# A change to a kernel

A Trainium2 kernel in raw Bass. Each change is traced through the code before it is run; then its result is given, and at the end why.

## The inputs

From the reference program:

~~~python
D_MODEL = 1024
BATCH = 1
SEQ = 512
DEPTH = 1
DEC_BATCH = 8
DEC_SEQ = 4
PAST_LEN = 1024
PAGE_SIZE = 128
NSA_HEADS = 8
NSA_KV = 2
HEAD_DIM = 64
NSA_GROUP = NSA_HEADS // NSA_KV
NSA_W = NSA_HEADS * HEAD_DIM
CMP_STRIDE = 16
CMP_LEN = 2 * CMP_STRIDE
CMP_HID = 128
SEL_BLK = 64
SEL_TOPK = 16
WINDOW = 512
Q_BLOCK = 64
ROPE_THETA = 500000.0
ROPE_DIM = HEAD_DIM // 4
HG_HEADS = 4
HG_DK = 128
HG_DV = 128
HG_W = HG_HEADS * HG_DV
HG_CHUNK = 32
MIX_W = NSA_W + HG_W
MEM_LEN = 256
CA_HEADS = 4
CA_HD = D_MODEL // CA_HEADS
FFN_HID = -(-8 * D_MODEL // (3 * 256)) * 256
IN_SIZES = [NSA_W, 3 * NSA_HEADS] + [NSA_KV * HEAD_DIM] * 6 + [HG_W] * 4
N_IN = sum(IN_SIZES)
EPS = 1e-6
FORCE_SCORE = 1e4
NEG = -1e30
kernel_name = "hymba_nsa_hgrn2_decoder_step"
~~~

The reference program's inputs, by name, type and shape:

~~~text
x_prompt: float32 [1, 512, 1024]
x_sample: float32 [8, 4, 1024]
cache_cmp_k: float32 [1, 80, 128, 2, 64]
cache_cmp_v: float32 [1, 80, 128, 2, 64]
cache_sel_k: float32 [1, 80, 128, 2, 64]
cache_sel_v: float32 [1, 80, 128, 2, 64]
cache_win_k: float32 [1, 8, 512, 2, 64]
cache_win_v: float32 [1, 8, 512, 2, 64]
state_hgrn: float32 [1, 8, 4, 128, 128]
cache_mem_k: float32 [1, 8, 256, 4, 256]
cache_mem_v: float32 [1, 8, 256, 4, 256]
page_table: int32 [8, 8]
mem_prompt: float32 [1, 256, 1024]
norm_mix: float32 [1, 1024]
w_in: float32 [1, 1024, 3352]
cmp_pe_k: float32 [1, 32, 64]
cmp_w1_k: float32 [1, 2048, 128]
cmp_w2_k: float32 [1, 128, 64]
cmp_pe_v: float32 [1, 32, 64]
cmp_w1_v: float32 [1, 2048, 128]
cmp_w2_v: float32 [1, 128, 64]
nsa_out_norm: float32 [1, 512]
hg_lb_logits: float32 [2, 512]
hg_out_norm: float32 [1, 512]
w_out: float32 [1, 1024, 1024]
norm_ca: float32 [1, 1024]
norm_mem: float32 [1, 1024]
ca_wq: float32 [1, 1024, 1024]
ca_wk: float32 [1, 1024, 1024]
ca_wv: float32 [1, 1024, 1024]
ca_wo: float32 [1, 1024, 1024]
norm_ffn: float32 [1, 1024]
ffn_w_gate: float32 [1, 1024, 2816]
ffn_w_up: float32 [1, 1024, 2816]
ffn_w_down: float32 [1, 2816, 1024]
final_norm: float32 [1024]
~~~

## The kernel

This version passes the check below. Parts that the changes do not touch are left out, as marked.

~~~python
from contextlib import ExitStack
import numpy as np
import concourse.bass as bass
from concourse import mybir
F32 = mybir.dt.float32
F32R = mybir.dt.float32r
I32 = mybir.dt.int32
ALU = mybir.AluOpType
ACT = mybir.ActivationFunctionType
AX = mybir.AxisListType.X
P = 128
DM = 1024
KT = DM // P
SEQ = 512
DB, DS = 8, 4
NSMP = DB * DS
TOK = SEQ + NSMP
# ... lines 18 to 22 left out
NH, NG, HD = 8, 2, 64
NR = NH // NG
GW = NG * HD
# ... lines 26 to 28 left out
WIN = 512
CHID = 128
HH, HK = 4, 128
# ... lines 32 to 51 left out
def constants():
    f = np.float32
    rows = np.arange(P)
# ... lines 55 to 105 left out
def plan():
    ring, last, chunks = [], {}, []
    splits, free, signalled = [], [], [0]
# ... lines 109 to 214 left out
    for m in range(HH):
        if m % 2 == 0:
            chunk("hg", m // 2)
        item("hg", m)
        half("hg", m // 2, m % 2, key=("hg", m))
# ... lines 220 to 292 left out
    hold = [("rs",)] + [("h",) + x for x in CGROUPS] + [("o", i) for i in range(QT)]
    for rd in range(2):
        hold += [("Ss", rd), ("PV", rd)]
    hold += [("As",), ("Sq",), ("osum",)] + [("rows", h) for h in range(HH)]
# ... lines 297 to 307 left out
def build(nc, a, out, cat):
    ring, hold, chunk_last, chunks, splits, split_free, raws, units = plan()
    ctx = ExitStack()
    with ctx:
        sems = {}
        def sem(name):
            if name not in sems:
                sems[name] = ctx.enter_context(nc.semaphore(name))
            return sems[name]
# ... lines 317 to 321 left out
        HOLD = ctx.enter_context(nc.psum_tensor("hold", [P, 1024], F32))
        psum_full = sem("psum_full")
        psum_free = [sem(f"psum_free{k}") for k in range(3)]
        hold_full, hold_free = sem("hold_full"), sem("hold_free")
# ... lines 326 to 354 left out
        top["hg"] = top["nsa"]
# ... lines 356 to 364 left out
        RAW = take("nsa", RAWS * 1024).rearrange("p (s n) -> p s n", s=RAWS)
# ... lines 366 to 383 left out
        XKP = take("nsa", 4 * 3 * 64, T0 + 5120)
# ... lines 385 to 396 left out
        hi = take("hg", 5 * 512).rearrange("p (t n) -> p t n", t=5)
        T = [None] * 8
        for L, n in ((2, TOK // 4), (7, SEQ // 128)):
            T[L] = take("hg", HH * n).rearrange("p (h n) -> p h n", h=HH)
        hsc = take("hg", TOK)
        kl_at = top["hg"]
        kltok = A[:, kl_at:kl_at + HH * 640].rearrange("p (h c n) -> p h c n", h=HH, c=5)
        for L, n in ((1, TOK // 2), (3, SEQ // 8), (4, SEQ // 16), (5, SEQ // 32), (6, SEQ // 64)):
            T[L] = take("hg", HH * n).rearrange("p (h n) -> p h n", h=HH)
        take("hg", 2 * TOK)
        assert top["hg"] >= kl_at + HH * 640
        hK, hQ, hF, hG = [take("hg", HH * TOK).rearrange("p (h t) -> p h t", h=HH) for _ in range(4)]
        T[0] = hF
        forget = [kT[:, 0, :], kT[:, 1, :], kcT.rearrange("p b n -> p (b n)")[:, 0:TOK], hK[:, 3, :]]
        AP_ = take("hg", HH * SEQ).rearrange("p (h t) -> p h t", h=HH)
        AS_ = take("hg", HH * NSMP).rearrange("p (h t) -> p h t", h=HH)
        Sst = take("hg", HH * QT * HK).rearrange("p (h c n) -> p h c n", h=HH, c=QT)
        S0 = take("hg", HH * 1024).rearrange("p (h n) -> p h n", h=HH)
        SQN = take("hg", 2 * 1024)
        Vbd = SQN.rearrange("p (s n) -> p s n", s=2)
        SQO = A[:, ARENA - 132:ARENA - 4]
        assert top["hg"] <= ARENA - 132
        osmp, orow = hsc[0:NSMP, 0:NSAW], SQN[0:NSMP, 3 * SEQ:4 * SEQ]
        mem_at = 2 * 2560 + HH * (TOK // 2 + TOK // 4 + SEQ // 8 * 2 - SEQ // 128) + 3 * TOK + 2 * HH * TOK
# ... lines 421 to 447 left out
        OPH, OPL = [rounded(n, base[over], KT * TOK).rearrange("p (k t) -> p k t", k=KT)
                    for n, over in (("operand_hi", "h_norm"), ("operand_lo", "mix"))]
        RXH, RXL = [rounded(n, base["arena"] + 4 * (raw_at + x * KT * TOK), KT * TOK).rearrange("p (k t) -> p k t", k=KT)
# ... lines 451 to 453 left out
        raw_pairs, norm_pairs = [rounded(n, base["arena"] + 4 * at, 2 * NSMP * KT).rearrange(
            "p (k x t) -> p k x t", k=KT, x=2) for n, at in (("raw_pairs", pairs_at), ("norm_pairs", pairs_at + 512))]
# ... lines 456 to 499 left out
        def tile_of(T, tt):
            at, n = (tt * P, P) if tt < QT else (SEQ, NSMP)
# ... lines 502 to 533 left out
        BY_ROWS, KH = ("cmp", "sel", "win", "q0", "q1", "hi0", "hi1", "wk", "wv"), KT // 2
        def split_view(name):
            w, s, c = wsl(name[:-1])
            if name[0] in BY_ROWS:
                w = w[:, :].rearrange("p (k n) -> p k n", k=KT)
                return w[:, name[-1] * KH:(name[-1] + 1) * KH], KH, 256, s, c
# ... lines 540 to 553 left out
        class SplitsLo:
            def __init__(self, e, ops, first):
                self.e, self.ops, self.x = e, ops, first
            def upto(self, x):
                while self.x <= x:
                    w, kk, cols, _, _ = split_view(list(splits)[self.x])
                    self.e.wait_ge(sem("weights_hi"), self.x + 1)
                    self.ops.tensor_tensor(half_of(WL, self.x, kk, cols), w,
                                           half_of(WH, self.x, kk, cols).bitcast(F32), ALU.subtract).then_inc(
                                               sem("weights_lo"), 1)
                    self.x += 1
        DVE_SPLITS = splits[("q1", 1)]
        WK, WQ = splits[("wk", 0, 0)], splits[("wq", 0, 0)]
        def full(e, key):
            e.wait_ge(psum_full, ring[key] + 1)
        def evac(e, key):
            e.wait_ge(psum_free[ring[key] % 3], ring[key] // 3 + 1)
# ... lines 571 to 581 left out
        def _(pe):
# ... lines 583 to 592 left out
            def token_tiles(tt):
                return (tt * P, P) if tt < QT else (SEQ, NSMP)
# ... lines 595 to 605 left out
            def token_major(name, keys):
                ps = [None, None]
                raw = name in ("cmp", "sel")
                rows, pairs = ((RXH, RXL), raw_pairs) if raw else ((OPH, OPL), norm_pairs)
                for m in range(2):
                    x = splits[(name, m)]
                    pe.wait_ge(sem("weights_lo"), x + 1)
                    if name == "win":
                        pe.wait_ge(sem("normed"), (m + 1) * KH)
                    w = [half_of(T, x, KH, 256) for T in (WH, WL)]
                    if m == 0:
                        ps[0] = open_item(keys[0])
                    for tt in range(QT):
                        if name == "cmp" and m == 0:
                            pe.wait_ge(sem("raw_lo"), TILES.index(tt) + 1)
                        for k in range(KH):
                            for i, (pw, px) in enumerate(passes):
                                last = mm(ps[0][:, tt * 256:(tt + 1) * 256],
                                          rows[px][:, m * KH + k, tt * P:(tt + 1) * P], w[pw][:, k, :],
                                          start=(m == 0 and k == 0 and i == 0 and tt % 2 == 0),
                                          stop=(m == 1 and k == KH - 1 and i == 2), skip_group_check=True)
                    if m == 1:
# ... lines 628 to 634 stand in the diff
                           start=(row == 0), stop=(row == KT - 1), skip_group_check=True)
                        last = mm(ps[1][0:NSMP, 0:256], pairs[:, row, 0, :], w[1][:, k, :], start=False,
                                  stop=(row == KT - 1), skip_group_check=True)
                    last.then_inc(psum_full if m else sem("half_used"), 1)
                    if name == "cmp" and m == 1:
                        scales_and_gains()
            def scales_and_gains():
                pe.wait_ge(sem("vec_in"), 16 * 10)
# ... lines 643 to 648 left out
                last.then_inc(hold_full, 1)
            def nothing(k):
                pass
            def split_product(name, ps, rows, xh, xl, ready, first, final, cols=P):
                x = splits[name]
                pe.wait_ge(sem("weights_lo"), x + 1)
                for i, k in enumerate(rows):
                    ready(k)
                    for p, (pw, px) in enumerate(passes):
                        for hf in range(2):
                            last = mm(ps[0:cols, hf * 512:hf * 512 + HALF],
                                      half_of((WH, WL)[pw], x, KT, cols)[:, i, :],
                                      (xh, xl)[px][:, k, hf * HALF:(hf + 1) * HALF],
                                      start=(first and i == 0 and p == 0), stop=(final and i == len(rows) - 1 and p == 2))
                return last
            def feature_major(c, n, ready=nothing):
                for m in range(2):
                    ps = open_item((c, 2 * n + m))
                    split_product((c, n, m), ps, range(KT), OPH, OPL, ready if m == 0 else nothing,
                                  True, True).then_inc(psum_full, 1)
            def normed(n):
                return lambda k: pe.wait_ge(sem("normed"), 8 * n + k + 1)
# ... lines 671 to 679 left out
            def cmp_transpose(kv, n):
                s, c = raw_count(("c", kv, n))
                pe.wait_ge(s, c)
                raw = RAW[:, raw_slot(("c", kv, n)), :]
                rows = P if n < 8 else SEQ // 8
                ps = open_item(("xk", kv, n))
                for j in range(8):
                    last = tr(ps[:, j * rows:(j + 1) * rows], raw[0:rows, j * GW:(j + 1) * GW],
                              ident[0:rows, 0:rows])
# ... lines 689 to 695 left out
            for name in ("cmp", "sel", "win"):
                token_major(name, [(name, "p"), (name, "s")])
            cached_tile(0)
            split_product(("gate", 0), open_item(("gate", "p")), range(KT), OPH, OPL, nothing, True, True,
# ... lines 700 to 718 left out
            def cmp_hidden_steps(x):
# ... lines 720 to 732 left out
                for k in range(16):
                    half, e, m = k // 8, k // 4 % 2, k % 4
                    last = mm(o, w[:, k, :], v[:, m, e, :, half:half + nb], start=(k == 0), stop=(k == 15))
                    if k == 15:
                        last.then_inc(hold_full, 1)
# ... lines 738 to 808 left out
            def score(n):
                i, r, s = units[n]
                ps = open_item(("S", n))
                for g in range(NG):
                    rows = slice(g * HD, (g + 1) * HD)
                    last = mm(ps[:, g * 512:g * 512 + (i + 1) * P], qrT[rows, r, i * P:(i + 1) * P],
                              kT[rows, s, 0:(i + 1) * P], start=True, stop=True)
# ... lines 816 to 825 left out
            def weigh(n):
# ... lines 827 to 844 left out
                if r == NR - 1 and s:
                    last.then_inc(hold_full, 1)
# ... lines 847 to 852 left out
            def sample_compressed():
# ... lines 854 to 857 left out
                for rd in range(2):
# ... lines 859 to 862 left out
                    for s in range(2):
                        at = rd * P + 64 + 32 * s
                        last = mm(ps[:, at:at + 32], qd[1], kT[:, s, SEQ:TOK], start=True, stop=True)
# ... lines 866 to 929 left out
            def selected_scores(rd):
# ... lines 931 to 933 left out
                for c in range(2):
                    for b in range(4):
                        rows = slice(32 * b, 32 * b + 32)
                        last = mm(HOLD[rows, c * 512:(c + 1) * 512], qbd[:, 1, rd * P + 32 * b:rd * P + 32 * b + 32],
                                  XK[b][:, c * 512:(c + 1) * 512], start=True, stop=True)
                last.then_inc(hold_full, 1)
# ... lines 940 to 980 left out
            def window_values(rd):
# ... lines 982 to 991 left out
                last.then_inc(hold_full, 1)
            def forget_product(h):
                ps, x = open_item(("hf", h)), splits[("hf", h // 2, h % 2)]
                pe.wait_ge(sem("weights_lo"), x + 1)
                for k in range(KT):
                    for i, (pw, px) in enumerate(passes):
                        for hf in range(2):
                            last = mm(ps[:, hf * 512:hf * 512 + HALF], half_of((WH, WL)[pw], x)[:, k, :],
                                      (OPH, OPL)[px][:, k, hf * HALF:(hf + 1) * HALF],
# ... lines 1001 to 1039 left out
            mm(ps[:, 0:SEQ], ones[:, :], SQN[:, 0:SEQ], start=True, stop=True).then_inc(psum_full, 1)
# ... lines 1041 to 1050 left out
            def level_scores(L):
# ... lines 1052 to 1057 left out
                if LEVELS[L] < DS:
# ... lines 1059 to 1061 left out
                    for h in range(HH):
                        at = SMP_AT[L] + h * ns
                        last = mm(HOLD[0:NSMP, at:at + ns], hK[:, h, SEQ:TOK], past(hQ[:, h, SEQ:TOK], L),
                                  start=True, stop=True)
                    if L == 2:
                        last.then_inc(hold_full, 1)
                nq = P // 2 if L else P
                for part in range(1 if L else 2):
                    ps = open_item(("A", L) if L else ("A", 0, part))
                    for x in range(HH if L else 2):
                        h = x if L else 2 * part + x
                        for c in range(QT):
                            cs, at = slice(c * P, (c + 1) * P), (x * QT + c) * nq
                            last = mm(ps[:, at:at + nq], hK[:, h, cs], past(hQ[:, h, cs], L), start=True, stop=True)
                    last.then_inc(psum_full, 1)
            def values_product(n):
                name = f"hi{n}"
                ps = open_item((name, "p"))
                for m in range(2):
                    x = splits[(name, m)]
                    pe.wait_ge(sem("weights_lo"), x + 1)
                    w = [half_of(T_, x, KH, 256) for T_ in (WH, WL)]
                    for tt in range(QT):
                        for k in range(KH):
                            for i, (pw, px) in enumerate(passes):
                                last = mm(ps[:, tt * 256:(tt + 1) * 256],
                                          (OPH, OPL)[px][:, m * KH + k, tt * P:(tt + 1) * P], w[pw][:, k, :],
                                          start=(m == 0 and k == 0 and i == 0 and tt % 2 == 0),
                                          stop=(m == 1 and k == KH - 1 and i == 2), skip_group_check=True)
                            if m == 0 and tt == 0 and k == 0:
                                last.then_inc(psum_full, 1)
                            if m == 1 and tt == QT - 1 and k == KH - 1:
# ... lines 1094 to 1097 left out
                    for k in range(KH):
                        for i, (pw, px) in enumerate(passes):
                            last = mm(values_smp(n), (OPH, OPL)[px][:, m * KH + k, SEQ:TOK], w[pw][:, k, :],
                                      start=(m == 0 and k == 0 and i == 0),
                                      stop=(m == 1 and k == KH - 1 and i == 2), skip_group_check=True)
                        if k == KH - 1:
# ... lines 1104 to 1134 left out
            def state_queries():
# ... lines 1136 to 1142 left out
                last.then_inc(hold_full, 1)
# ... lines 1144 to 1155 left out
            def hg_output(h):
                hs = slice(h * HK, (h + 1) * HK)
                ps = open_item(("o", h))
                pe.wait_ge(sem("scores_done"), 1)
# ... lines 1160 to 1169 left out
            def hg_sum(h):
# ... lines 1171 to 1177 left out
                if h == HH - 1:
                    last.then_inc(hold_full, 1)
            def rows_of_norm(h):
# ... lines 1181 to 1185 left out
                last.then_inc(hold_full, 1)
            def sample_state(h):
# ... lines 1188 to 1192 left out
                last.then_inc(hold_full, 1)
# ... lines 1194 to 1274 left out
            def keys_t(x):
                for u in range(2):
                    ps = open_item(("cx", x, u))
                    for q in range(2):
                        raw, s, c = cross_in("k", 2 * (2 * u + q) + x // 4)
# ... lines 1280 to 1286 left out
            def sample_scores(x):
# ... lines 1288 to 1298 left out
                last.then_inc(hold_full if x == 7 else sem("cross_keys_used"), 1)
# ... lines 1300 to 1364 left out
            def sample_values(odd):
# ... lines 1366 to 1368 left out
                for hf in range(2):
# ... lines 1370 to 1375 left out
                    if odd == 1:
                        last.then_inc(sem("cross_values_used") if hf == 0 else hold_full, 1)
# ... lines 1378 to 1400 left out
            def crossed_late(k):
                pe.wait_ge(sem("crossed"), KT + (KH + k // 2 + 1 if k < KH else CH + k + 1))
# ... lines 1403 to 1420 left out
            for k in range(KT):
# ... lines 1422 to 1429 left out
                normed(2)(k)
                for i, (pw, px) in enumerate(passes):
                    for hf in range(2):
                        last = mm(ps[:, hf * 512:hf * 512 + HALF], half_of((WH, WL)[pw], x)[:, k, :],
                                  (OPH, OPL)[px][:, k, hf * HALF:(hf + 1) * HALF],
                                  start=(k == 0 and i == 0), stop=(k == KT - 1 and i == 2), skip_group_check=True)
            last.then_inc(psum_full, 1)
            split_product(("ffg", 0, 1), open_item(("ffg", 1)), range(KT), OPH, OPL, nothing, True, True).then_inc(
# ... lines 1438 to 1457 left out
            def final_rows(ps, tt, rows):
                at, n = token_tiles(tt)
                for k in rows:
# ... lines 1461 to 1488 left out
        def _(act):
# ... lines 1490 to 1492 left out
            def sigmoid(x, done):
                step(fn(x, x, ACT.Ln, bias=1.0))
                fn(x, x, EXP, scale=-1.0).then_inc(done, 1)
# ... lines 1496 to 1505 left out
            def split_to(x):
                while split_next[0] <= x:
                    y = split_next[0]
                    w, kk, cols, loaded, c = split_view(list(splits)[y])
                    act.wait_ge(loaded, c)
                    split_slot_free(act, y)
                    fn(half_of(WH, y, kk, cols), w, COPY).then_inc(sem("weights_hi"), 1)
                    split_next[0] += 1
# ... lines 1514 to 1516 left out
            for i, tt in enumerate(TILES):
# ... lines 1518 to 1520 left out
                if i == 1:
                    split_to(0)
            split_to(1)
# ... lines 1524 to 1528 left out
            split_to(3)
            act.wait_ge(hold_full, hold[("rs",)] + 1)
            step(fn(GV[:, V_MIX + KT:], HOLD[:, 640 + V_MIX + KT:640 + ROWV], COPY))
            fn(RSTD[:, :], HOLD[:, 0:TOK], COPY).then_inc(hold_free, 1)
            def normed_hi(rows):
                for k in rows:
                    act.wait_ge(sem("x_normed"), k + 1)
                    fn(OPH[:, k, :], xnorm[:, k % 2, :], COPY).then_inc(sem("normed_hi"), 1)
            act.wait_ge(sem("x_rstd"), 1)
            act.wait_ge(sem("cleared"), 5)
            def sample_low(key, n, **scaled):
                full(act, key)
                if n >= 2:
                    evac(act, (("cmp", "sel", "win")[n - 2], "s"))
                fn(SLO[:, n % 2, :], slot(key)[NSMP:2 * NSMP, 0:256], COPY, **scaled).then_inc(sem("sample_low"), 1)
            def cmp_rows(x, j):
                kv, g4 = CGROUPS[x]
                rows = P if g4 < 2 else SEQ // 8
                key = ("xk", kv, group_tiles(kv, g4)[j])
                full(act, key)
                if g4 < 2:
                    dst = block_rows(x).rearrange("p (m e b g s) -> p b g m e s", m=4, e=2, b=4, g=NG)[:, j]
                else:
                    dst = block_rows(x).rearrange("p (m e g s) -> p g m e s", m=4, e=2, g=3)
                from_ = slot(key)[:, 0:8 * rows].rearrange("p (m a s e) -> p a m e s", m=4, a=2, e=2)
                for g in range(NG):
                    for e in range(2):
                        ins = fn(dst[e * HD:(e + 1) * HD, g], from_[g * HD:(g + 1) * HD, e], COPY)
# ... lines 1557 to 1560 left out
            for name, dst in (("cmp", None), ("sel", 0), ("win", 1)):
                kp, ks_ = (name, "p"), (name, "s")
                x = splits[(name, 0)]
                split_to(x + 2)
                if dst != 0:
                    full(act, kp)
                if dst is None:
# ... lines 1568 to 1573 left out
                    split_to(x + 3)
                    sample_low(ks_, 0, scale=rs5[0:NSMP, QT:QT + 1])
                    normed_hi(range(KH))
                elif dst == 0:
                    normed_hi(range(KH, KT))
                    split_to(x + 3)
                    full(act, kp)
                    for tt in range(QT):
                        step(fn(ksw[:, tt, dst, :], p4(slot(kp))[:, tt, 0:GW], COPY, scale=rs5[:, tt:tt + 1]))
                        ins = fn(vtok[:, tt, dst, :], p4(slot(kp))[:, tt, GW:256], COPY, scale=rs5[:, tt:tt + 1])
# ... lines 1584 to 1587 left out
                    split_to(x + 3)
                    sample_low(ks_, 1, scale=rs5[0:NSMP, QT:QT + 1])
                else:
                    step(fn(ksw[:, 0:QT, dst, :], p4(slot(kp))[:, :, 0:GW], COPY))
                    fn(vtok[:, 0:QT, dst, :], p4(slot(kp))[:, :, GW:256], COPY).then_inc(freed(kp), 1)
                    split_to(x + 3)
                    sample_low(ks_, 1 + dst)
            cmp_rows(0, 0)
            copy_out(("gate", "p"), two(gateT[0:24, :]), halves(slot(("gate", "p")))[0:24])
            split_to(splits[("q0", 1)])
            for n in range(2):
                kp, ks_ = (f"q{n}", "p"), (f"q{n}", "s")
                q4 = qtok.rearrange("p t (r g d) -> p t r g d", r=NR, g=NG)
                if n == 0:
                    split_to(splits[("q1", 0)])
                copy_out(kp, q4[:, 0:QT, :, n, :], p4(slot(kp)).rearrange("p t (r d) -> p t r d", r=NR))
                if n == 0:
                    split_to(splits[("q1", 1)])
# ... lines 1606 to 1624 left out
            def gelu_exp(x):
# ... lines 1626 to 1628 left out
                sigmoid(HT[:, 0:w], sem("gelu_sigmoid"))
# ... lines 1630 to 1681 left out
            for n in range(len(units)):
# ... lines 1683 to 1690 left out
                if n in (2, 3):
                    split_to(splits[("hf", 0, n - 2)])
# ... lines 1693 to 1720 left out
            def keys_in(kind, rd, x):
                if kind == "skT" and rd:
                    act.wait_ge(psum_full, ring[("Sw", 0)] + 1)
                elif kind == "wkT":
                    act.wait_ge(hold_full, hold[("Ss", rd)] + 1)
# ... lines 1726 to 1733 left out
            def forget_sigmoid(h):
                split_to(splits[("hf", 0, 0)] + h + 2)
                evac(act, ("hf", h))
                sigmoid(forget[h], sem("forget_sigmoid"))
# ... lines 1738 to 1755 left out
            fn(SQN.rearrange("p (r t) -> p r t", r=NR), ONT[:, :, 0:SEQ], ACT.Square).then_inc(sem("nsa_squares"), 1)
# ... lines 1757 to 1762 left out
            rsqrt(RSTD[:, 0:SEQ], MEAN[:, 0:SEQ])
            act.wait_ge(sem("smp_o_in"), 16)
            fn(XKB[0:NSMP, 0:NSAW], osmp, ACT.Square, accum_out=ss[0:NSMP, QT:QT + 1]).then_inc(sem("smp_squares"), 1)
            for h in range(HH):
                copy_out(("hq", h), two(hQ[:, h, :]), halves(slot(("hq", h))))
                if h < 2:
                    split_to(splits[("hq", 0, 0)] + h + 2)
# ... lines 1770 to 1772 left out
            split_to(splits[("hi0", 1)])
            for n in range(2):
                kp = (f"hi{n}", "p")
                cs = slice(n * 256, (n + 1) * 256)
                x = splits[(f"hi{n}", 0)]
                split_to(x + 2)
                act.wait_ge(sem("values_full"), n + 1)
                fn(hi[:, 0:QT, cs], p4(slot(kp)), COPY).then_inc(freed(kp), 1)
                split_to(x + 3)
# ... lines 1782 to 1784 left out
            def mixed_hi(k):
                fn(OPH[:, k, :], MX[:, k, :] if k >= 4 else ONT[:, k, :], COPY).then_inc(sem("mixed_hi"), 1)
            def keys_to_rows(h):
                key = ("klT", h)
                full(act, key)
                step(fn(kltok[:, h, 0:QT, :], slot(key)[:, 0:512].rearrange("p (c n) -> p c n", c=4), COPY))
                fn(kltok[0:NSMP, h, QT, :], slot(key)[0:NSMP, 512:640], COPY).then_inc(freed(key), 1)
            for h in range(HH):
                key = ("hg", h)
# ... lines 1794 to 1800 stand in the diff
                if h == HH - 1:
# ... lines 1802 to 1809 stand in the diff
            def out_squares(h):
                key = ("o", h)
                full(act, key)
                fn(hK[:, h, :], slot(key)[:, 0:TOK], ACT.Square).then_inc(sem("o_squares"), 1)
            for h in range(HH):
                out_squares(h)
                if h == 2:
                    act.wait_ge(sem("mem_in"), 16)
                    for m in range(2):
# ... lines 1819 to 1823 left out
            for h in range(HH):
                act.wait_ge(hold_free, hold[("rows", h)] + 1)
                mixed_hi(4 + h)
            for k in range(KT):
                if k % 4 == 0:
                    split_to(splits[("wout", 1, k // 4)])
# ... lines 1830 to 1835 left out
            split_to(WK + 3)
            mem_out("wk", 0)
            split_to(WK + 4)
            rsqrt(RSTD[:, :], MEAN[:, :])
            split_to(WK + 5)
            mem_out("wk", 1)
            full(act, ("wout", KT - 1))
            for k in range(KT):
                evac(act, ("wout", k))
                fn(OPH[:, k, :], X[:, k, :], COPY, scale=GV[:, V_CA + k:V_CA + k + 1]).then_inc(sem("normed_hi"), 1)
                split_to(WK + 6 + k)
# ... lines 1847 to 1853 left out
            split_to(WK + 15)
            mem_out("wv", 2)
            split_to(WQ + 1)
# ... lines 1857 to 1860 left out
            for n in range(KT):
                split_to(splits[("wq", 0, 0)] + n + 2)
# ... lines 1863 to 1918 left out
            for k in range(KT):
                fn(CRH[:, k, HALF:SEQ], MX[:, k, HALF:SEQ], COPY).then_inc(sem("crossed_hi"), 1)
            key = ("csO",)
            full(act, key)
            for h in range(CH):
                fn(CRH[:, 2 * h:2 * h + 2, SEQ:TOK].rearrange("p k (b t) -> p k b t", b=DB), cross_rows(slot(key), h),
# ... lines 1925 to 1927 left out
            for k in range(KT):
                if k < KT - 1:
                    split_to(splits[("wo", 0, 0)] + k + 2)
                evac(act, ("wo", k))
                fn(OPH[:, k, :], X[:, k, :], COPY, scale=GV[:, V_FFN + k:V_FFN + k + 1]).then_inc(sem("normed_hi"), 1)
            split_to(splits[("ffg", 0, 1)])
# ... lines 1934 to 1937 left out
            for n in range(FT // 2):
                for m in range(2):
                    j = 2 * n + m
                    split_to(F0 + 4 * n + m + 2)
                    act.wait_ge(sem("gate_in"), j + 1)
                    step(fn(fsig[:, m, :], ftmp[:, m, :], EXP, scale=-1.0))
                    sigmoid(fsig[:, m, :], sem("gate_sig"))
                for m in range(2):
                    j = 2 * n + m
                    split_to(F0 + 4 * n + m + 4)
                    act.wait_ge(sem("hidden_raw"), j + 1)
                    fn(HIDH[:, j, :], htmp, COPY).then_inc(sem("hidden_hi"), 1)
            split_to(len(splits) - 1)
# ... lines 1951 to 1958 left out
        def _(dve):
# ... lines 1960 to 1979 left out
            def inverse_rms(key, n, width, scratch, beside=None):
# ... lines 1981 to 1987 left out
                if beside:
                    beside.upto(WK + 4)
                refine(RSTD[:, 0:n], MEAN[:, 0:n], scratch)
                if beside:
                    beside.upto(WK + 5)
            def gained_lo(n, k):
                dve.wait_ge(sem("normed_hi"), KT * n + k + 1)
                g = GV[:, gain_at[n] + k:gain_at[n] + k + 1]
                stt(OPL[:, k, :], X[:, k, :], g, OPH[:, k, :].bitcast(F32), ALU.mult, ALU.subtract).then_inc(
                    sem("normed"), 1)
# ... lines 1998 to 2009 left out
            lo = SplitsLo(dve, v, 0)
# ... lines 2011 to 2016 left out
            for i, tt in enumerate(TILES):
# ... lines 2018 to 2022 left out
                if i == 2:
                    raw_low(0)
                    raw_low(1)
                    lo.upto(0)
# ... lines 2027 to 2029 left out
            lo.upto(1)
# ... lines 2031 to 2037 left out
            lo.upto(3)
# ... lines 2039 to 2042 left out
            def normed_rows(first, end):
                for k in range(first, end + 1):
                    if k < end:
                        if k > 1:
                            dve.wait_ge(sem("normed"), k - 1)
                        stt(xnorm[:, k % 2, :], X[:, k, :], GV[:, V_MIX + k:V_MIX + k + 1], RSTD[:, :], ALU.mult,
                            ALU.mult).then_inc(sem("x_normed"), 1)
                    if k > first:
                        dve.wait_ge(sem("normed_hi"), k)
                        tt_(OPL[:, k - 1, :], xnorm[:, (k - 1) % 2, :], OPH[:, k - 1, :].bitcast(F32),
                            ALU.subtract).then_inc(sem("normed"), 1)
# ... lines 2054 to 2073 left out
            normed_rows(0, KH)
            lo.upto(splits[("win", 0)])
            normed_rows(KH, KT)
            for n, name in ((1, "sel"), (2, "win")):
                lo.upto(splits[("win", 1)] if n == 1 else splits[("q0", 0)])
# ... lines 2079 to 2081 left out
            for s in ("sel", "win"):
# ... lines 2083 to 2085 left out
            def cmp_rows(x, j):
# ... lines 2087 to 2089 left out
                dst = block_rows(x).rearrange("p (m e b g s) -> p b g m e s", m=4, e=2, b=4, g=NG)[:, j]
                from_ = slot(key)[:, :].rearrange("p (m a s e) -> p a m e s", m=4, a=2, e=2)
                for g in range(NG):
                    for e in range(2):
                        ins = cp(dst[e * HD:(e + 1) * HD, g], from_[g * HD:(g + 1) * HD, e])
# ... lines 2095 to 2099 left out
            lo.upto(splits[("q0", 1)])
            lo.upto(splits[("q1", 0)])
# ... lines 2102 to 2108 left out
            lo.upto(DVE_SPLITS)
# ... lines 2110 to 2113 left out
            def pe_column(kv):
# ... lines 2115 to 2117 left out
                else:
                    dve.wait_ge(hold_full, hold[("h", 0, 2)] + 1)
                src = GV[:, V_PEK + 16 * kv:V_PEK + 16 * kv + 16].rearrange("p (h e m) -> p h e m", h=2, e=2)
                dst = XKP.rearrange("p (m e a s) -> p a s e m", m=4, e=2, a=3)[:, 2, 0:2]
                for half in range(2):
                    ins = cp(dst[:, half], src[:, half])
# ... lines 2124 to 2132 left out
            def gelu_in_steps(n):
# ... lines 2134 to 2136 left out
                dve.wait_ge(hold_full, hold[("h", kv, g4)] + 1)
                if n == 2:
                    full(dve, ("kvc", 0, 0))
                if n in (0, 3):
                    dve.wait_ge(hold_full, hold[("h", kv, 2)] + 1)
# ... lines 2142 to 2167 left out
            for rot in range(2):
# ... lines 2169 to 2171 left out
                for g in range(NG):
                    for r in range(NR):
                        gs = slice(g * HD, (g + 1) * HD)
                        o = qbd[gs, rot, :].rearrange("p (b g r t) -> p b g r t", b=DB, g=NG, r=NR)[:, :, g, r, :]
                        step(cp(o, src[gs, r, SEQ:TOK].rearrange("p (b t) -> p b t", b=DB)))
# ... lines 2177 to 2227 left out
            def rows_out(i):
                dve.wait_ge(hold_full, hold[("o", i)] + 1)
# ... lines 2230 to 2291 left out
            def sample_scores(rd):
                step(cp(sS[:, 1024:1056], fresh[rd][:, 0:32]))
                step(cp(wS[:, 512:544], fresh[rd][:, 32:64]))
                dve.wait_ge(hold_full, hold[("Ss", rd)] + 1)
# ... lines 2296 to 2312 left out
            def sample_mixed(rd):
# ... lines 2314 to 2320 left out
                dve.wait_ge(hold_full, hold[("PV", rd)] + 1)
# ... lines 2322 to 2345 left out
            tt_(SQN[:, 0:SEQ], SQN[:, 0:SEQ], SQN[:, SEQ:2 * SEQ], ALU.add).then_inc(sem("nsa_sum"), 1)
# ... lines 2347 to 2353 left out
            for h in range(HH):
# ... lines 2355 to 2358 left out
                if h == 0:
                    inverse_rms(("nsum",), SEQ, NSAW, SQN[:, 1024:1024 + SEQ])
                    for r in range(NR):
                        step(stt(ONT[:, r, 0:SEQ], ONT[:, r, 0:SEQ], GV[:, V_NSA + r:V_NSA + r + 1], RSTD[:, 0:SEQ],
                                 ALU.mult, ALU.mult))
                    dve.wait_ge(sem("smp_squares"), 1)
                    tl = slice(QT, QT + 1)
# ... lines 2366 to 2373 left out
            tt_(ONT[:, :, SEQ:TOK], slot(key)[:, 0:NR * NSMP].rearrange("p (r t) -> p r t", r=NR),
# ... lines 2375 to 2379 left out
            def spans(L):
                bl = LEVELS[L]
                n = TOK if bl < DS else SEQ
# ... lines 2383 to 2413 left out
            def take_sample_scores():
                dve.wait_ge(hold_full, hold[("As",)] + 1)
# ... lines 2416 to 2431 left out
            def out_gate(h):
                G = hG[:, h, :]
                dve.wait_ge(sem("gate_sigmoid"), h + 1)
# ... lines 2435 to 2445 left out
            dve.sem_inc(sem("scores_done"), 1)
            out_gate(0)
            out_gate(1)
            dve.wait_ge(hold_full, hold[("Sq",)] + 1)
# ... lines 2450 to 2452 left out
            dve.wait_ge(hold_free, hold[("Sq",)] + 1)
            dve.sem_inc(sem("state_queries"), 1)
            def mixed_lo(k):
                dve.wait_ge(sem("mixed_hi"), k + 1)
                tt_(OPL[:, k, :], MX[:, k, :] if k >= 4 else ONT[:, k, :], OPH[:, k, :].bitcast(F32),
# ... lines 2458 to 2473 left out
            def out_taken(h):
                key = ("o", h)
                dve.wait_ge(sem("o_squares"), h + 1)
                stt(MX[:, 4 + h, :], slot(key)[:, 0:TOK], GV[:, V_HG + h:V_HG + h + 1], hG[:, h, :], ALU.mult,
# ... lines 2478 to 2487 left out
            def out_scaled(h):
                dve.wait_ge(hold_full, hold[("rows", h)] + 1)
                tt_(two(MX[:, 4 + h, :]), two(MX[:, 4 + h, :]), halves(HOLD), ALU.mult).then_inc(hold_free, 1)
            def state_new(h):
                dve.wait_ge(hold_full, hold[("dSs", h)] + 1)
                dve.wait_ge(sem("state_scaled"), h + 1)
# ... lines 2494 to 2504 left out
            dve.wait_ge(hold_full, hold[("osum",)] + 1)
# ... lines 2506 to 2531 left out
            def residual(name, n_norm, after=None):
                for m in range(KT):
# ... lines 2534 to 2550 left out
                    if name == "wout" and m == 6:
                        dve.wait_ge(sem("weights_lo"), WK)
                        mem_lo.upto(WK)
            mem_lo = SplitsLo(dve, v, WK)
            residual("wout", 1)
            mem_lo.upto(WK + 3)
            inverse_rms(("sum", 1), TOK, DM, SQ[1][:, 0, :], mem_lo)
            for k in range(KT):
                gained_lo(1, k)
                mem_lo.upto(WK + 6 + k)
            mem_lo.upto(WQ - 1)
# ... lines 2562 to 2568 left out
            def cross_max(i):
                key = ("cS", i)
                full(dve, key)
                x = slice(4 * (i % 2), 4 * (i % 2) + 4)
# ... lines 2573 to 2576 left out
            def cross_scaled(i):
                x = slice(4 * (i % 2), 4 * (i % 2) + 4)
# ... lines 2579 to 2583 left out
            for n in range(KT):
# ... lines 2585 to 2593 left out
                for b2 in range(2):
                    at = 16 * b2 + 4 * (n // 2)
                    step(cp(qbc[:, n, b2::2, at:at + DS],
                            QC[:, n, SEQ:TOK].rearrange("p (b t) -> p b t", b=DB)[:, b2::2, :]))
# ... lines 2598 to 2612 left out
            dve.wait_ge(hold_full, hold[("cS",)] + 1)
# ... lines 2614 to 2619 left out
            def crossed_lo(rows, cs=slice(HALF, SEQ)):
                for k in rows:
# ... lines 2622 to 2626 left out
            crossed_lo(EARLY, slice(0, HALF))
# ... lines 2628 to 2630 left out
            dve.wait_ge(hold_full, hold[("cO",)] + 1)
# ... lines 2632 to 2634 left out
            for h in range(CH):
                dve.wait_ge(sem("crossed_hi"), 2 * KT + h // 2 * 2 + 2)
                pair = [T_[:, 2 * h:2 * h + 2, SEQ:TOK].rearrange("p k (b t) -> p k b t", b=DB) for T_ in (CRL, CRH)]
                ins = tt_(pair[0], cross_rows(slot(key), h), pair[1].bitcast(F32), ALU.subtract)
                ins.then_inc(sem("crossed"), 1)
            dve.wait_ge(sem("crossed"), KT + KH + CH)
# ... lines 2641 to 2685 left out
        def _(pool):
# ... lines 2687 to 2690 left out
            gathered = [0]
            def gather(count):
                for name in gather_list[gathered[0]:gathered[0] + count]:
                    raw_free(pool, name)
                    if name[0] == "c":
                        src, b = a["cache_cmp_" + "kv"[name[1]]], name[2]
                    else:
                        src, b = a["cache_sel_" + name[0][1]], 4 * name[1] + name[2]
                    g.indirect_dma_start(KV[raw_slot(name)], None, src.rearrange(
# ... lines 2700 to 2708 stand in the diff
            g.memset(qbd.rearrange("p k n -> p (k n)"), 0.0).then_inc(sem("cleared"), 1)
# ... lines 2710 to 2718 stand in the diff
                            ALU.add).then_inc(sem("page_rows"), 1)
            pool.wait_ge(sem("page_rows"), 1)
            full(pool, ("sel", "s"))
            gather(RAWS)
            def flat(name):
                return out[name].rearrange("l b t g d -> (l b t) (g d)")
            def store_rows(kind, src, s):
                g.dma_start(flat("p_" + kind).rearrange("(t p) c -> p t c", p=P), src[:, 0:QT]).then_inc(s, 16)
            counts = {"kv_out": 0}
            def kv_store(kind, src):
                store_rows(kind, src, sem("kv_out"))
                counts["kv_out"] += 16
                if kind[:3] != "win":
# ... lines 2732 to 2746 left out
            for s, name in enumerate(("sel", "win")):
# ... lines 2748 to 2751 left out
            for s, name in enumerate(("sel", "win")):
# ... lines 2753 to 2764 left out
            lo = SplitsLo(pool, g, DVE_SPLITS + 1)
            lo.upto(splits[("hf", 0, 1)])
# ... lines 2767 to 2771 left out
            for b in range(4):
                g.dma_start(scr_o[DS * b:DS * b + DS, :].rearrange("t (h d) -> h t d", h=NH),
                            oacc[32 * b:32 * b + 32, 512:576]).then_inc(sem("smp_o_out0"), 16)
            lo.upto(splits[("hg", 0, 0)])
            def values_diag(h):
                if h >= 2:
                    pool.wait_ge(hold_full, hold[("dSs", h - 2)] + 1)
                g.tensor_tensor(Vbd[0:NSMP, h % 2, :].rearrange("p (b e) -> p b e", b=DB),
# ... lines 2780 to 2786 stand in the diff
            def state_out(h):
                pool.wait_ge(sem("state_new"), h + 1)
                g.dma_start(out["s_hgrn"][0, :, h].rearrange("b d e -> d b e"),
                            S0[:, h, :].rearrange("p (b e) -> p b e", b=DB)).then_inc(sem("hg_stored"), 16)
            for n in range(2):
                for b in range(DB):
                    rows = (WIN - DS) * GW
                    src = a["cache_win_" + "kv"[n]].rearrange("l b t g d -> (l b) (t g d)")[b, DS * GW:WIN * GW]
                    dst = out["s_win_" + "kv"[n]].rearrange("l b t g d -> (l b) (t g d)")[b, 0:rows]
                    g.dma_start(dst.rearrange("(a n) -> a n", a=16),
                                src.rearrange("(a n) -> a n", a=16)).then_inc(sem("win_out"), 16)
# ... lines 2798 to 2809 stand in the diff
                if h < 2:
                    values_diag(h + 2)
                state_out(h)
            pool.wait_ge(sem("hg_stored"), 16 * (HH + 1))
            pool.sem_inc(sem("store_phase"), 1)
            pool.wait_ge(sem("dve_phase"), 2)
            g.memset(qbc.rearrange("p k b n -> p (k b n)"), 0.0).then_inc(sem("cross_cleared"), 1)
            for c, name, src in (("wk", "p_mem_k", mst), ("wv", "p_mem_v", mv)):
                if c == "wv":
                    pool.wait_ge(sem("weights_lo"), WQ)
                    lo = SplitsLo(pool, g, WQ)
                    lo.upto(WQ + 1)
# ... lines 2822 to 2828 left out
            lo.upto(splits[("wq", 3, 1)])
# ... lines 2830 to 2832 left out
            lo.upto(splits[("wo", 0, 1)])
            pool.wait_ge(sem("mem_v_out"), 16)
            pool.sem_inc(sem("store_phase"), 1)
            lo.upto(len(splits) - 1)
            pool.wait_ge(sem("win_out"), 16 * 2 * DB)
        @block.sync
        def _(sp):
            def cols(name, at, n):
                return a[name][0, :, at:at + n].rearrange("(k p) n -> p k n", p=P)
            src = {("cmp",): cols("w_in", C_CK, 256), ("sel",): cols("w_in", C_SK, 256),
                   ("win",): cols("w_in", C_WK, 256), ("gate",): cols("w_in", C_G, 24)}
            for n in range(2):
# ... lines 2845 to 2847 left out
                for c, at in (("hf", C_HF), ("hq", C_HQ), ("hg", C_HG)):
# ... lines 2849 to 2861 left out
            def weights(name):
                n = chunks[name]
                if n >= WRING:
# ... lines 2865 to 2867 left out
                    elif before_ == ("cv",):
                        sp.wait_ge(hold_full, hold[("cO",)] + 1)
                    else:
                        sp.wait_ge(sem("weights_lo"), max(x for name_, x in splits.items() if name_[:-1] == before_) + 1)
                dst, loaded, _ = wsl(name)
                if name[0] == "wout":
                    dst, cs = dst.rearrange("p (k n) -> p k n", k=KT), slice(256 * name[1], 256 * name[1] + 256)
                    for g in range(NG):
                        sp.dma_start(dst[g * HD:(g + 1) * HD, 0:NR], a["w_out"][0, g * 256:(g + 1) * 256, cs].rearrange(
                            "(r d) n -> d r n", d=HD)).then_inc(loaded, 16)
                    sp.dma_start(dst[:, NR:KT], a["w_out"][0, NSAW:, cs].rearrange("(k p) n -> p k n", p=P)).then_inc(
# ... lines 2879 to 2882 left out
                sp.dma_start(dst[:, 0:kk * w].rearrange("p (k n) -> p k n", k=kk), s).then_inc(loaded, 16)
            def prompt_rows(kv):
# ... lines 2885 to 2887 left out
                sp.dma_start(RAW[0:SEQ // 8, raw_slot(name), :], out["p_cmp_" + "kv"[kv]].rearrange(
# ... lines 2889 to 2901 left out
            for name, at, rows in (("norm_ca", V_CA, 8), ("norm_mem", V_MEM, 8),
                                   ("norm_ffn", V_FFN, 8), ("hg_out_norm", V_HG, 4)):
                sp.dma_start(VECS[at:at + rows, :], a[name][0].rearrange("(k p) -> k p", p=P)).then_inc(sem("vec_in"), 16)
# ... lines 2905 to 2927 left out
            sp.wait_ge(hold_full, hold[("o", QT - 1)] + 1)
# ... lines 2929 to 2934 left out
            sp.wait_ge(hold_full, hold[("PV", 0)] + 1)
# ... lines 2936 to 2954 left out
            for c in order[chunks[("hg", 0)]:out_at + 2]:
# ... lines 2956 to 2981 left out
            for tt in range(QT + 1):
                evac(sp, ("y", tt))
                if tt < QT:
                    dst, n = out["y_prompt"][0, tt * P:(tt + 1) * P, :], P
                else:
                    dst, n = out["y_sample"].rearrange("b t n -> (b t) n"), NSMP
                sp.dma_start(dst, ymid[0:n, tt, :]).then_inc(sem("y_out"), 16)
            sp.wait_ge(sem("y_out"), 16 * (QT + 1))
_OUTS = [("y_prompt", (1, SEQ, DM)), ("y_sample", (DB, DS, DM))]
_OUTS += [(f"p_{k}_{x}", (1, 1, SEQ, NG, HD)) for k in ("cmp", "sel", "win") for x in "kv"]
# ... lines 2992 to 3010 left out
~~~

## The check

Each version is built for the chip and then run in the instruction-level simulator with its race detector on. The run must end, and the outputs must be finite and agree with the reference within bounds. A version can fail by a data race, a semaphore race, a deadlock, NaN or inf, wrong values, a read of memory that it has not written, or a refusal by the build. The simulator fills memory that was never written with NaN and refuses most reads of bytes that still belong to an earlier tile.

## Change 1, to the kernel above

~~~diff
--- before.py
+++ after.py
@@ -628,7 +628,7 @@
                         last.then_inc(psum_full, 1)
                     else:
                         ps[1] = open_item(keys[1])
-                    pe.wait_ge(sem("sample_pairs"), 2 if raw else 4)
+                    pe.wait_ge(sem("sample_pairs"), 2 if raw else 4 if (name, m) == ("win", 0) else 6)
                     for k in range(KH):
                         row = m * KH + k
                         mm(ps[1][0:2 * NSMP, 0:256], pairs[:, row].rearrange("p x t -> p (x t)"), w[0][:, k, :],
@@ -1794,7 +1794,11 @@
                 full(act, key)
                 step(fn(two(hG[:, h, :]), halves(slot(key)), EXP, scale=-1.0))
                 fn(two(hF[:, h, :]), halves(slot(key)), COPY).then_inc(freed(key), 1)
-                split_to(splits[("hg", 0, 0)] + h + 2)
+                if h == HH - 1:
+                    evac(act, key)
+                    sigmoid(hG[:, h, :], sem("gate_sigmoid"))
+                if h < HH - 1:
+                    split_to(splits[("hg", 0, 0)] + h + 2)
                 if h == 2:
                     keys_to_rows(2)
                     keys_to_rows(3)
@@ -1802,8 +1806,10 @@
                     act.wait_ge(sem("nsa_ready"), 1)
                     for f in range(4):
                         mixed_hi(f)
-                evac(act, key)
-                sigmoid(hG[:, h, :], sem("gate_sigmoid"))
+                    split_to(splits[("hg", 0, 0)] + h + 2)
+                else:
+                    evac(act, key)
+                    sigmoid(hG[:, h, :], sem("gate_sigmoid"))
                 if h == 1:
                     keys_to_rows(0)
                     keys_to_rows(1)
@@ -2700,9 +2706,9 @@
                         "l n (r t) g d -> (l n r) (t g d)", r=PROWS), bass.IndirectOffsetOnAxis(
                             PGROW[:, b:b + 1], axis=0)).then_inc(raw_count(name)[0], 16)
                 gathered[0] += count
-            def sample_columns(dst, *both):
+            def sample_columns(dst, *both, rows=slice(0, KT)):
                 for x in range(2):
-                    g.tensor_copy(dst[:, :, x, :], both[x][:, :, SEQ:TOK]).then_inc(sem("sample_pairs"), 1)
+                    g.tensor_copy(dst[:, rows, x, :], both[x][:, rows, SEQ:TOK]).then_inc(sem("sample_pairs"), 1)
             pool.wait_ge(sem("raw_lo"), QT + 1)
             sample_columns(raw_pairs, RXH, RXL)
             pool.wait_ge(sem("x_squares"), QT + 1)
@@ -2710,9 +2716,10 @@
             g.memset(qtok[:, QT, :], 0.0).then_inc(sem("cleared"), 1)
             g.memset(ksw[:, QT, :, :].rearrange("p s d -> p (s d)"), 0.0).then_inc(sem("cleared"), 1)
             g.memset(kcT[:, 8, :], 0.0).then_inc(sem("cleared"), 1)
-            pool.wait_ge(sem("normed_hi"), KT)
-            pool.wait_ge(sem("normed"), KT)
-            sample_columns(norm_pairs, OPH, OPL)
+            for rows in (slice(0, KH), slice(KH, KT)):
+                pool.wait_ge(sem("normed_hi"), rows.stop)
+                pool.wait_ge(sem("normed"), rows.stop)
+                sample_columns(norm_pairs, OPH, OPL, rows=rows)
             pool.wait_ge(sem("pages_in"), 16 * NPAGE)
             pool.wait_ge(sem("cst_in"), 16)
             g.tensor_scalar(PGROW[:, :], PGID[:, :], float(PROWS), cst("page_row"), ALU.mult,
@@ -2780,7 +2787,6 @@
                                 bc(hi[0:NSMP, QT, h * HK:(h + 1) * HK], 1, DB), bc(cst("bsel")[0:NSMP, :], 2, HK),
                                 ALU.mult).then_inc(sem("v_diag"), 1)
             def state_scaled(h):
-                full(pool, ("o", h))
                 x = S0[:, h, :].rearrange("p (b e) -> p b e", b=DB)
                 g.tensor_tensor(x, x, bc(T[2][:, h, SEQ // DS:TOK // DS], 2, HK), ALU.mult).then_inc(
                     sem("state_scaled"), 1)
@@ -2798,12 +2804,14 @@
             pool.wait_ge(sem("values_in"), 2)
             values_diag(0)
             values_diag(1)
+            pool.wait_ge(sem("scores_done"), 1)
+            pool.wait_ge(hold_full, hold[("Sq",)] + 1)
+            for h in range(HH):
+                state_scaled(h)
             lo.upto(splits[("wout", 0, 1)])
             pool.wait_ge(sem("state_steps"), 16)
             g.dma_start(out["p_hgrn"][0, 0].rearrange("h d e -> d h e"), Sst[:, :, QT - 1, :]).then_inc(
                 sem("hg_stored"), 16)
-            for h in range(HH):
-                state_scaled(h)
             for h in range(HH):
                 if h < HH - 1:
                     lo.upto(splits[("wout", h + 1, 1)])
~~~

### Trace

Step 1. The hunks in order.
- PE `token_major`: the `sample_pairs` wait becomes 2 for raw, 4 for ("win", 0), 6 for ("win", 1).
- ACT gate loop, first part: for h = 3, `evac` and `sigmoid` on `hG[:, 3, :]` move up. The split moves out of h = 3's early position.
- ACT gate loop, second part: h = 3 splits after `mixed_hi(0..3)`; the other h keep `evac` and `sigmoid` in an `else`.
- Pool `sample_columns` gains a `rows` slice, which bounds `norm_pairs`, OPH and OPL.
- Pool norm pairs run in two halves behind `normed_hi` and `normed` at 4, then 8.
- `state_scaled` loses `full(pool, ("o", h))`.
- Pool adds waits on `scores_done` and `hold_full` at Sq, and runs the four `state_scaled` calls before `lo.upto(splits[("wout", 0, 1)])`.

Step 2. Count `sample_pairs`. The raw call makes two increments, giving 2. The norm loop with rows 0:4 makes two more, giving 4. Rows 4:8 make two more, giving 6. All come from Pool in program order. cmp and sel wait for 2. win m=0 reads `pairs[:, row]` for rows 0 to 3 with `row = m * KH + k`, and 4 means both x = 0 and x = 1 copies of those rows. win m=1 reads rows 4 to 7 and waits for 6. The conditional parses as `2 if raw else (4 if ... else 6)`. Every number matches its bytes.

Step 3. Does a half read OPH or OPL too early? `normed_hi` is raised per k by ACT after `OPH[:, k, :]`, in order. `normed` is raised by DVE after `OPL[:, k - 1, :]`. At 4 each, rows 0 to 3 are written. Pool reads `both[x][:, rows, SEQ:TOK]`, rows 0 to 3, while ACT and DVE write rows 4 and up: disjoint bytes. `rows.stop` is 4, then 8. The operands are SBUF on both sides, legal for Pool, with both sides shaped [128, 4, 32].

Step 4. Does the earlier write of `norm_pairs` hit live data? It is 2 * 32 * 8 = 512 elements at `pairs_at + 512`, after `raw_pairs` with its own 512, so the two do not meet. The matmuls of sel read `raw_pairs` only. Where `xnorm` and other temporaries lie is left out; the printed lines show no overlap. This remains an unseen point.

Step 5. Can the split wait block? Pool waits for `normed` at 4, which comes from `normed_rows(0, KH)`. DVE then runs `lo.upto(splits[("win", 0)])` and the second half, neither of which needs the pairs. PE reaches win after sel, and sel needs only 2. No cycle forms.

Step 6. ACT, h = 0, 1, 2. `if h == HH - 1` is false, `split_to(base + h + 2)` runs, keys for h = 2 follow, then the `else` branch runs `evac` and `sigmoid`. This is the old order. `gate_sigmoid` climbs 1, 2, 3.

Step 7. ACT, h = 3. After `full`, `EXP` writes hG in a `step` and `COPY` writes hF with `freed(key)`. `evac` then waits for that release, and `sigmoid` does Ln and EXP, raising `gate_sigmoid` to 4. It needs nothing from `mixed_hi`. `evac` and `sigmoid` run once for h = 3, because the later pair sits in the `else`. DVE `out_gate` waits for h + 1, and values arrive in the same h order.

Step 8. Does `mixed_hi` overwrite OPH while PE reads it? It still follows `full(act, ("hg", 3))`, the last product of that group, so the old protection stands. The `nsa_ready` wait is kept.

Step 9. The split for h = 3 targets base + 5. The hg group holds four splits (two chunks, two halves), so base + 4 and + 5 are the next entries, which Pool's `lo.upto(splits[("wout", 0, 1)])` suggests are wout 0,0 and 0,1. Is any consumer starved? Pool waits for `weights_hi` there, and ACT issues the split after `nsa_ready`. The hg halves reach base + 3 by h = 1, so the `("hg", 3)` product that ACT needs at h = 3 has its high half already. No wait of h = 3 needs the delayed split.

Step 10. The removed `full(pool, ("o", h))` ordered Pool's in-place write of `S0[:, h, :]` behind PE. Which PE reads of S0 stand before it? The state query item raises `hold_full` at Sq, and DVE then frees it and signals `state_queries`; `SQO` is 128 columns, fitting that result. The new `pool.wait_ge(hold_full, hold[("Sq",)] + 1)` covers the query matmuls and, through PE, the S0 load. PE matmuls complete in program order, as the Trainium skill's TensorE page says, so an increment on the last one covers the rest. The bodies of `state_queries` and `hg_output` are left out; a read of S0 inside `hg_output` would be unprotected, though the separate query item and `SQO` argue against it.

Step 11. `T[2]` is the other input. `hg_output` waits for `scores_done`, so the old `full` on ("o", h) carried it transitively. The new direct wait for `scores_done` keeps the same edge from DVE. That signal is a `dve.sem_inc`, a sequencer operation that does not itself prove completion; the DVE lines just before it are left out. PE leans on the same signal, and the T[2] levels feed score work that is earlier than it.

Step 12. Deadlock on Pool: it now blocks on `scores_done` and Sq before the low parts of wout. DVE raises `scores_done` before `out_gate(0)` and before its own Sq wait. PE's hg products and scores use earlier splits, whose low parts were issued by Pool at or before `lo.upto(splits[("hg", 0, 0)])` and in the left-out stretch before `values_in`. `v_diag` for heads 0 and 1 is issued ahead of the new waits. wout is needed only after the outputs. SP may stall on a wout chunk whose ring slot awaits `weights_lo`, but the scores need no such load in the printed lines.

Step 13. Downstream: `state_new(h)` waits for dSs h and for `state_scaled` at h + 1; four increments still come in head order. `state_steps` at 16 still guards the `p_hgrn` store. `values_diag(h + 2)` keeps its dSs guard. The `hg_stored` total of 16 * (HH + 1) is unchanged.

Step 14. No count mismatch, missing edge or cycle appears in the printed lines. The riskiest new access is Pool's in-place write of S0 before the o items finish, closed by `pool.wait_ge(hold_full, hold[("Sq",)] + 1)` with `scores_done`. What remains is a data race if a hidden line of `hg_output` reads S0, or if something live shares the `norm_pairs` bytes. The forecast is a pass.

Verdict before the run: it passes the check (chance of passing: 86 in 100).

### Result

The version deadlocked.

~~~text
DeadlockException: Deadlock detected!
simulate(): machine quiescent with 52 timeline(s) still parked — deadlock:
  core 0 I-11273: parked on SemWait { wait: SyncWait { sync_type: semaphore, id: 219, ant_name: Some("gate_sigmoid"), wait_mode: sem_ge_imm, wait_value: Some(2), wait_reg: None }, receive_overhead_ns: 7 }
  core 0 I-12487: parked on SemWait { wait: SyncWait { sync_type: semaphore, id: 104, ant_name: Some("hold_full"), wait_mode: sem_ge_imm, wait_value: Some(17), wait_reg: None }, receive_overhead_ns: 35 }
  core 0 I-12820: parked on SemWait { wait: SyncWait { sync_type: semaphore, id: 141, ant_name: Some("weights_lo"), wait_mode: sem_ge_imm, wait_value: Some(25), wait_reg: None }, receive_overhead_ns: 0 }
[cut]
~~~

## Trying a fix

Three of 52 parked waits are printed; the rest is cut. `gate_sigmoid` 2 is DVE's `out_gate(1)`. `hold_full` 17 matches Pool's new Sq wait: ("rs",), six h, four o, four Ss/PV and As precede Sq. `weights_lo` 25 is split 24, ("hg", 0, 1), after 11 splits up to q1 and four each of hf, hq and hi; PE likely waits for it before product ("hg", 1). Pool's printed work stops at `lo.upto(splits[("hg", 0, 0)])`; the other three hg low halves came only inside `lo.upto(splits[("wout", 0, 1)])`, which the change placed behind the added Sq wait. PE therefore waits for Pool, Pool for PE's state queries, and ACT's second sigmoid for PE. A repair must issue the remaining hg low halves before that wait; the early scaling can stay.

~~~diff
--- before.py
+++ after.py
@@ -2805,4 +2805,5 @@
             values_diag(0)
             values_diag(1)
+            lo.upto(splits[("hg", 1, 1)])
             pool.wait_ge(sem("scores_done"), 1)
             pool.wait_ge(hold_full, hold[("Sq",)] + 1)
~~~

Split 25 needs ACT's high half at h = 0 and split 26 the one at h = 1; each follows a product whose low half is already issued, so all four hg products can finish before Pool waits for Sq. The wout halves stay behind Sq, and outputs need them only later. Counts and order stay unchanged. The risks are an unseen dependency of the state queries, or a race on S0 or T[2] that the deadlock hid. Chance of passing: 85 in 100.

The patched version passed the check.

The run shows that issuing the low halves of all four hg splits before Pool's Sq wait removes the deadlock; it was not run on a chip. It does not show that Sq needs all four, so "A repair must issue the remaining hg low halves before that wait" says more than the run: the message names only split 24, and PE's order is left out. The patch cures the fault, gives up no part of the change, and keeps the wout halves behind the scaling. "Counts and order stay unchanged" is false for order: three hg low halves now precede four `state_scaled` calls. The try's "likely" marks a guess at PE's left-out order. No run tested the other hunks alone.

## Why change 1 failed

An in-order queue must not wait for work that needs one of its own later instructions. The rule comes from the code. Before the change, nothing printed on Pool made these low halves wait for PE's Sq: `lo.upto(splits[("wout", 0, 1)])` followed `values_diag(1)` directly, and the scaling came after it. A chip would hang too, since these semaphore waits can never be met.

The trace in hindsight. Step 12 went wrong. It said the hg products "use earlier splits, whose low parts were issued by Pool at or before `lo.upto(splits[("hg", 0, 0)])`". That call stops at the first of four hg splits, a number that step 9 had itself counted. The step also named a "left-out stretch before `values_in`", but from that call to the `values_in` wait all of Pool's lines are printed, in the kernel or the diff, and none issues another low half. The assumption that "wout is needed only after the outputs" treated `lo.upto(splits[("wout", 0, 1)])` as wout work alone, but `SplitsLo.upto` runs `while self.x <= x` from the index it had reached.

The printed DVE lines gave a further warning: `out_gate(1)`, which needs item `("hg", 1)`, stands before DVE's own Sq wait. Numbering the splits and asking which of them PE needs before Sq would have exposed the risk. Step 9 counted only the high halves made by ACT, and that count holds. Step 14 repeated the error of step 12 when it said that no cycle appears in the printed lines and forecast a pass. The data race left open in steps 10 and 14 was not reported; the patched version keeps that access and passed.

To carry over. When a wait is placed ahead of a cumulative call such as `lo.upto(n)`, list every index that call produces and check that nothing needed to satisfy the wait consumes one of them.
